# A change to a kernel

A Trainium2 kernel in raw Bass. Each change is traced through the code before it is run; then its result is given, and at the end why.

## The inputs

From the reference program:

~~~python
D_MODEL = 1024
BATCH = 1
SEQ = 512
DEPTH = 1
N_META = 16
RET_HEADS = 4
RET_QK_HEAD = 128
RET_V_HEAD = 256
RET_CHUNK = 128
ROPE_BASE = 10000.0
HY_WIDTH = D_MODEL
HY_SHORT_CONV = 3
HY_EMB_DIM = 33
HY_FILTER_ORDER = 64
HY_FAST_DECAY_PCT = 0.3
HY_SLOW_DECAY_PCT = 1.5
HY_DECAY_TARGET = 1e-2
N_EXPERTS = 16
EC_CAPACITY = 2
D_FF_EXPERT = 2 * D_MODEL
RMS_EPS = 1e-6
RET_QK_W = RET_HEADS * RET_QK_HEAD
RET_V_W = RET_HEADS * RET_V_HEAD
IN_SPLITS = (RET_QK_W, RET_QK_W, RET_V_W, RET_V_W, 3 * HY_WIDTH, D_MODEL, D_MODEL)
IN_PROJ_W = sum(IN_SPLITS)
kernel_name = 'hybrid_retention_hyena_ecmoe_encoder'
_drawn_inputs = setup_inputs
def setup_inputs(seed: int = 0) -> dict:
    key = jax.random.key(seed)
    ks = iter(jax.random.split(key, 40))
    f32 = jnp.float32
    L = DEPTH
    def nrm(shape, scale):
        return jax.random.normal(next(ks), shape, f32) * scale
    hh = jnp.arange(RET_HEADS, dtype=f32)
    decay_base = jnp.log(2.0 ** (5.0 + hh) - 1.0)
    return {
        'x': nrm((BATCH, SEQ, D_MODEL), 1.0),
        'meta_tokens': nrm((N_META, D_MODEL), 1.0),
        'norm1_g': 1.0 + nrm((L, D_MODEL), 0.01),
        'w_in': nrm((L, D_MODEL, IN_PROJ_W), D_MODEL ** -0.5),
        'ret_decay_fwd': decay_base[None] + nrm((L, RET_HEADS), 0.1),
        'ret_decay_bwd': decay_base[None] + nrm((L, RET_HEADS), 0.1),
        'ret_head_norm_g': 1.0 + nrm((L, RET_V_W), 0.01),
        'w_ret_out': nrm((L, RET_V_W, D_MODEL), RET_V_W ** -0.5),
        'hy_conv_w': nrm((L, HY_SHORT_CONV, 3 * HY_WIDTH), HY_SHORT_CONV ** -0.5),
        'hy_conv_b': nrm((L, 3 * HY_WIDTH), 0.01),
        'hy_filt_w1': nrm((L, HY_EMB_DIM, HY_FILTER_ORDER), HY_EMB_DIM ** -0.5),
        'hy_filt_b1': nrm((L, HY_FILTER_ORDER), 0.01),
        'hy_filt_w2': nrm((L, HY_FILTER_ORDER, HY_FILTER_ORDER), HY_FILTER_ORDER ** -0.5),
        'hy_filt_b2': nrm((L, HY_FILTER_ORDER), 0.01),
        'hy_filt_w3': nrm((L, HY_FILTER_ORDER, HY_FILTER_ORDER), HY_FILTER_ORDER ** -0.5),
        'hy_filt_b3': nrm((L, HY_FILTER_ORDER), 0.01),
        'hy_filt_freq': 1.0 + nrm((L, HY_FILTER_ORDER), 0.01),
        'hy_filt_w4': nrm((L, HY_FILTER_ORDER, 2 * HY_WIDTH), 0.1 * HY_FILTER_ORDER ** -0.5),
        'hy_skip': nrm((L, HY_WIDTH), 1.0),
        'w_hy_out': nrm((L, HY_WIDTH, D_MODEL), HY_WIDTH ** -0.5),
        'w_o': nrm((L, D_MODEL, D_MODEL), D_MODEL ** -0.5),
        'norm2_g': 1.0 + nrm((L, D_MODEL), 0.01),
        'w_router': nrm((L, D_MODEL, N_EXPERTS), D_MODEL ** -0.5),
        'w_exp_gate': nrm((L, N_EXPERTS, D_MODEL, D_FF_EXPERT), D_MODEL ** -0.5),
        'w_exp_up': nrm((L, N_EXPERTS, D_MODEL, D_FF_EXPERT), D_MODEL ** -0.5),
        'w_exp_down': nrm((L, N_EXPERTS, D_FF_EXPERT, D_MODEL), D_FF_EXPERT ** -0.5),
        'final_norm_g': 1.0 + nrm((D_MODEL,), 0.01),
    }
def setup_inputs(seed=0):
    import zlib
    import numpy as np
    out = dict(_drawn_inputs(seed))
    spreads = {}
    factors = {'norm1_g': 4.359,
     'ret_head_norm_g': 64.0,
     'hy_conv_b': 5.168,
     'hy_filt_b1': 8.0,
     'hy_filt_b2': 8.0,
     'hy_filt_b3': 8.0,
     'hy_filt_freq': 8.0,
     'norm2_g': 40.832,
     'final_norm_g': 31.413}
    for name, (base, spread) in spreads.items():
        noise = np.random.default_rng([zlib.crc32(name.encode()), seed]).standard_normal(out[name].shape)
        drawn = base * np.exp(spread * noise) if base else spread * noise
        out[name] = __import__('jax').numpy.asarray(drawn.astype(out[name].dtype))
    for name, factor in factors.items():
        out[name] = (out[name] * factor).astype(out[name].dtype)
    return out
~~~

## The kernel

This version passes the check below. Parts that the changes do not touch are left out, as marked.

~~~python
from contextlib import ExitStack
import concourse.bass as bass
from concourse import mybir
F32 = mybir.dt.float32
F16 = mybir.dt.float16
U32 = mybir.dt.uint32
ALU = mybir.AluOpType
ACT = mybir.ActivationFunctionType
AX_X = mybir.AxisListType.X
D, SEQ, NMETA, HEADS, DK, DV = 1024, 512, 16, 4, 128, 256
T = SEQ + NMETA
E, FF = 16, 2048
CAP = 2 * T // E
ROUNDS = -(-CAP // 8)
GR = -(-CAP // 32)
EPS = 1e-6
KD = D // 128
TS = [(0, NMETA)] + [(NMETA + 128 * i, 128) for i in range(SEQ // 128)]
NT = len(TS)
CUT = TS[3][0]
P0 = 512 - CUT
CW = 256
HALF = 512
UW = TS[-1][0] + T
U0 = TS[-1][0]
W_S = 2.0 ** 8
Z_S = 2.0 ** -2
F_S = 2.0 ** 6
G_S = 2.0 ** -8
YA_S = 2.0 ** -4
YB_S = 2.0 ** -6
MIX_S = 2.0 ** -4
MAGIC = 1.5 * 2.0 ** 23
TWO_PI = 6.283185307179586
PI_HI = 6.28125
PI_LO = TWO_PI - PI_HI
PI_IN = 3.1415925
C_G1, C_RG, C_CW, C_CB, C_SK, C_DF, C_DB, C_WR, N_PAR = 0, 8, 16, 88, 112, 120, 124, 128, 256
C_TOK, C_EPS, N_CON = 0, 5, 8
F_W1, F_W2, F_W3, F_B, F_FQ, N_FP = 0, 64, 128, 192, 195, 196
def chunk_list():
    out = []
    for hf in range(2):
        for part in (1, 2, 0):
            out += [("w_in", 3072 + D * part + HALF * hf + CW * c) for c in range(2)]
    out += [("w_in", CW * c) for c in range(4)]
    out += [("w_in", 1024 + CW * c) for c in range(4)]
    out += [("w_in", 2048 + CW * c) for c in range(4)]
    for c in range(4):
        out += [("w_in", 6144 + CW * c), ("w_ret_out", CW * c)]
    for c in range(4):
        out += [("w_in", 7168 + CW * c), ("w_hy_out", CW * c)]
    out += [("w_o", CW * c) for c in range(4)]
    return out
CHUNKS = chunk_list()
NCH = len(CHUNKS)
C_Q, C_V, C_GR, C_A, C_B, C_O = 12, 16, 20, 24, 32, 40
MOE_CH = 12
SLOTS = 6
def job_list():
    jobs = []
    def add(name, sem, count):
        jobs.append((name, sem, count))
# ... lines 64 to 122 left out
JOBS = job_list()
AT = {name: n for n, (name, _, _) in enumerate(JOBS)}
NJ = len(JOBS)
LAST_JOB = []
# ... lines 127 to 143 left out
SEMS = ("consts filt_params dft_fwd dft_inv win tables rows2 h_tok h_again g_rows moe_consts out_stored "
# ... lines 145 to 148 left out
        "dec_exp dec_ln dec_neg mask_arg mask_ready rot_mul rot_a rot_ready v_evac sc_ready sq_ready rms_root rms_inv "
        "silu_ready og_ready yain_prod yain_hi yain_split gate_ready mix_a mix_b mix_sum mix_hi mix_split h_add "
        "rms2_sq rms2_root rms2_inv xn2_ready xt_evac lg_zero logits_in lg_sub lg_exp lg_aff work_in "
        "idx_found xn2_hi xn2_lo cols_in blk_ready idx_row sel_ready xe_done xcur_pad chain "
        "xcur_ready chunk_used st_ready silu_g hid_ready hidt_done hidt_ready ye_act ye_dve scat_done moe_add "
        "fin_sq fin_root fin_inv fin_ready").split()
def build(nc, A, out):
    ctx = ExitStack()
    with ctx:
        base = (nc.sbuf_base + 63) // 64 * 64
        SM, XN, YA, YB = 0, 4096, 4096 + 21120, 4096 + 2 * 21120
        RAW = YB + 16896
        SPL = RAW + 24576
        TOP = SPL + 24576
        END = TOP + SLOTS * 16384
        ctx.enter_context(nc.sbuf_tensor("arena", [128, (END + base - nc.sbuf_base) // 4 + 8], F32))
        def sb(name, shape, dt, off):
            return nc.alloc_sbuf_tensor_at(name, shape, dt, offset=base + off)
        S = {n: ctx.enter_context(nc.semaphore("s_" + n)) for n in SEMS}
        raw_in = [ctx.enter_context(nc.semaphore(f"s_raw_in{i}")) for i in range(3)]
        slot_in = [ctx.enter_context(nc.semaphore(f"s_slot_in{i}")) for i in range(SLOTS)]
        ps_all = ctx.enter_context(nc.psum_tensor("ps_all", [128, 4096], F32))
        par = sb("par", [128, N_PAR], F32, SM)
        con = sb("con", [128, N_CON], F32, SM + 1024)
        ident = sb("ident", [128, 128], F32, SM + 1056)
# ... lines 174 to 194 left out
        st = sb("st", [CAP, SEQ], F32, YB)
        ye = sb("ye", [CAP, D], F32, YB + 2048)
        junk2 = sb("junk2", [128, D], F32, YB + 2048 + 4096)
        hidt = sb("hidt", [128, GR, 4, 128], F32, YB + 2048 + 8192)
        xcur = sb("xcur", [128, KD, 32 * GR], F32, XN)
        sel = sb("sel", [128, NT, CAP], F16, XN + 3072)
        hid = sb("hid", [128, GR, 512], F32, XN + 4096)
        hg = sb("hg", [128, GR, 512], F32, XN + 4096 + 6144)
        raw = [sb(f"raw{i}", [128, KD, CW], F32, RAW + 8192 * i) for i in range(3)]
        wsp = [sb(f"wsp{i}", [128, 2, KD, CW], F16, SPL + 8192 * i) for i in range(3)]
        g2b = sb("g2b", [128, D], F32, RAW)
# ... lines 206 to 210 left out
        xn2p = sb("xn2p", [128, NT, 2, D], F16, SPL)
        work = sb("work", [E, T], F32, SPL + 20480)
        slot = [sb(f"slot{i}", [128, 4096], F32, TOP + 16384 * i) for i in range(SLOTS)]
        upad = [sb(f"upad{i}", [128, T + 2], F32, TOP + 2144 * i) for i in range(2)]
        acc = [sb(f"acc{i}", [128, T], F32, TOP + 4288 + 2112 * i) for i in range(2)]
        zt_c = sb("zt_c", [128, 4, T], F32, TOP + 8512)
        fp_ = sb("filt_sum_parts", [128, NT, 2, HALF], F16, TOP + 16960)
# ... lines 218 to 247 left out
        def pair(n, a=0, b=1024, p=128):
            q = n % 4
            return ps_all[0:p, 1024 * q + a:1024 * q + b]
        def full(n, p0=0, p1=128):
            q = n % 4
            return ps_all[p0:p1, 1024 * q + P0:1024 * q + P0 + T]
        def dram(ap):
            return ap
        w = {k: A[k][0].rearrange("(k p) n -> p k n", p=128) for k in ("w_in", "w_ret_out", "w_hy_out", "w_o")}
        w_gate, w_up, w_down = A["w_exp_gate"][0], A["w_exp_up"][0], A["w_exp_down"][0]
        def moe_src(e, c):
            if c < 8:
                q = c % 4
                m = w_gate if c < 4 else w_up
                return m[e].rearrange("(p k) n -> p k n", k=KD)[:, 2 * q:2 * q + 2, :]
            return w_down[e].rearrange("(j p s) n -> j p s n", j=4, s=4)[c - 8]
        def moe_dst(c):
            s = slot[c % SLOTS][:, :]
            return s.rearrange("p (k n) -> p k n", k=2 if c < 8 else 4)
# ... lines 267 to 271 left out
            def load_chunk(n):
                if n >= 3:
                    sp.wait_ge(S["raw_lo"], n - 2)
                name, c0 = CHUNKS[n]
                sp.dma_start(raw[n % 3][:, :, :], w[name][:, :, c0:c0 + CW]).then_inc(raw_in[n % 3], 16)
            def load_first(c):
                sp.dma_start(moe_dst(c), moe_src(0, c)).then_inc(slot_in[c], 16)
# ... lines 279 to 309 left out
            def load(e, c, used):
                if c != 8:
                    sp.wait_ge(S["chunk_used"], used + 1 if c == 7 else used)
                sp.dma_start(moe_dst(c), moe_src(e, c)).then_inc(slot_in[c % SLOTS], 16)
# ... lines 314 to 360 left out
        def _(act):
# ... lines 362 to 366 left out
            def raw_hi(n):
                if n >= NCH:
                    return
                act.wait_ge(raw_in[n % 3], 16 * (n // 3 + 1))
                if n >= 3:
                    act.wait_ge(S["tile_done"], LAST_JOB[n - 3] + 1)
                nc.scalar.activation(wsp[n % 3][:, 0, :, :], raw[n % 3][:, :, :], ACT.Copy, scale=W_S).then_inc(S["raw_hi"], 1)
# ... lines 374 to 385 left out
            def sine(l):
                act.wait_ge(S["filt_red"], l + 1)
                nc.scalar.activation(hdn[:, :], farg[:, :], ACT.Sin).then_inc(S["sin_ready"], 1)
            def u_evac(u):
                hf, r = divmod(u, 12)
                part, i = divmod(r, 4)
                j = AT[("U", hf, (1, 2, 0).index((1, 2, 0)[part]), i)]
                ct = (8, 16, 0)[part] + 4 * hf + i
                act.wait_ge(S["tile_done"], j + 1)
                if u >= 2:
                    act.wait_ge(S["u_used"], u - 1)
                nc.scalar.activation(upad[u % 2][:, 1:T + 1], full(j), ACT.Copy, scale=1.0 / W_S).then_inc(S["u_evac"], 1)
                nc.scalar.activation(acc[u % 2][:, :], full(j), ACT.Identity, scale=cw[:, ct:ct + 1],
                                     bias=par[:, C_CB + ct:C_CB + ct + 1]).then_inc(S["u_evac"], 1)
# ... lines 400 to 466 left out
            for c in range(4):
                raw_hi(C_GR + 2 + c)
                for j in (2 * c, 2 * c + 1):
# ... lines 470 to 473 left out
                    act.wait_ge(S["yain_prod"], j + 1)
                    nc.scalar.activation(yain[:, j, 0, :], tb[j % 2][:, :], ACT.Copy).then_inc(S["yain_hi"], 1)
            for c in range(4):
                raw_hi(C_A + 2 + 2 * c)
                for j in (2 * c, 2 * c + 1):
                    act.wait_ge(S["tile_done"], AT[("GA", j)] + 1)
                    if j >= 2:
                        act.wait_ge(S["mix_a"], j - 1)
                    nc.scalar.activation(sgt[j % 2][:, :], full(AT[("GA", j)]), ACT.Sigmoid, scale=1.0 / W_S).then_inc(S["gate_ready"], 1)
                raw_hi(C_A + 3 + 2 * c)
            for c in range(4):
                raw_hi(C_B + 2 + 2 * c)
                for j in (2 * c, 2 * c + 1):
# ... lines 487 to 489 left out
                    else:
                        act.wait_ge(S["mix_a"], KD)
                    nc.scalar.activation(sgt[j % 2][:, :], full(AT[("GB", j)]), ACT.Sigmoid, scale=1.0 / W_S).then_inc(S["gate_ready"], 1)
                raw_hi(C_B + 3 + 2 * c)
                for j in (2 * c, 2 * c + 1):
                    act.wait_ge(S["mix_sum"], j + 1)
                    nc.scalar.activation(mixp[:, j, 0, :], tb[j % 2][:, :], ACT.Copy).then_inc(S["mix_hi"], 1)
            raw_hi(C_O + 2)
            raw_hi(C_O + 3)
            for k, (_, p) in enumerate(TS):
# ... lines 500 to 503 left out
                act.wait_ge(S["rms2_sq"], k + 1)
                nc.scalar.activation(root[0:p, k:k + 1], ss[0:p, k:k + 1], ACT.Sqrt, bias=eps[0:p, :], scale=1.0 / D).then_inc(S["rms2_root"], 1)
            for k, (_, p) in enumerate(TS):
                act.wait_ge(S["xn2_ready"], k + 1)
                if k == 0:
                    act.wait_ge(S["tile_done"], AT[("WO", 3, NT - 1)] + 1)
                nc.scalar.activation(xn2p[0:p, k, 0, :], xn2[0:p, k, :], ACT.Copy).then_inc(S["xn2_hi"], 1)
            for j in range(KD):
                act.wait_ge(S["tile_done"], AT[("XT", j)] + 1)
                nc.scalar.activation(xn2t[:, j, :], full(AT[("XT", j)]), ACT.Copy).then_inc(S["xt_evac"], 1)
            act.wait_ge(S["lg_sub"], 1)
            nc.scalar.activation(lgs[:, :, :], lgs[:, :, :], ACT.Exp).then_inc(S["lg_exp"], 1)
            def evac_x(e):
                act.wait_ge(S["xe_done"], e + 1)
                for b in range(2):
                    src = ps_all[:, 3072 + 512 * b:3072 + 512 * b + 4 * CAP].rearrange("p (k c) -> p k c", k=4)
                    nc.scalar.activation(xcur[:, 4 * b:4 * b + 4, 0:CAP], src, ACT.Copy).then_inc(S["xcur_ready"], 1)
            act.wait_ge(S["xcur_pad"], 1)
            evac_x(0)
            def moe(e, last):
                act.wait_ge(S["chunk_used"], e * MOE_CH + 4)
                nc.scalar.activation(hg[:, :, :].rearrange("p g n -> p (g n)"), ps_all[:, 0:512 * GR], ACT.Silu).then_inc(S["silu_g"], 1)
                if not last:
                    act.wait_ge(S["chunk_used"], e * MOE_CH + 8)
                    evac_x(e + 1)
                act.wait_ge(S["hidt_done"], e + 1)
                nc.scalar.activation(hidt[:, :, :, :].rearrange("p g s c -> p (g s c)"), ps_all[:, 0:512 * GR], ACT.Copy).then_inc(S["hidt_ready"], 1)
                act.wait_ge(S["chunk_used"], e * MOE_CH + 12)
                for g in range(GR):
                    r = min(32, CAP - 32 * g)
                    for nq in range(2):
                        nc.scalar.activation(ye[32 * g:32 * g + r, 256 * nq:256 * nq + 256],
                                             ps_all[32 * nq:32 * nq + r, 1536 + 512 * g:1792 + 512 * g], ACT.Copy).then_inc(S["ye_act"], 1)
            with act.Fori(0, E - 1) as e:
                moe(e, False)
            moe(E - 1, True)
            for k in range(1, NT):
                act.wait_ge(S["moe_add"], (E - 1) * 4 + k)
                if k > 1:
                    act.wait_ge(S["fin_sq"], k - 1)
                nc.scalar.activation(junk2[:, :], h[:, k, :], ACT.Square, accum_out=ss[:, k:k + 1]).then_inc(S["fin_sq"], 1)
                act.wait_ge(S["fin_sq"], k)
                nc.scalar.activation(root[:, k:k + 1], ss[:, k:k + 1], ACT.Sqrt, bias=eps, scale=1.0 / D).then_inc(S["fin_root"], 1)
        @block.vector
        def _(dve):
            chain = [0]
            def link(ins):
                chain[0] += 1
                ins.then_inc(S["chain"], 1)
                dve.wait_ge(S["chain"], chain[0])
            def raw_lo(n):
                if n >= NCH:
                    return
                dve.wait_ge(S["raw_hi"], n + 1)
                nc.vector.scalar_tensor_tensor(wsp[n % 3][:, 1, :, :], raw[n % 3][:, :, :], W_S, wsp[n % 3][:, 0, :, :],
                                               ALU.mult, ALU.subtract).then_inc(S["raw_lo"], 1)
            for i in range(2):
                nc.vector.memset(upad[i][:, 0:1], 0.0).then_inc(S["border"], 1)
                nc.vector.memset(upad[i][:, T + 1:T + 2], 0.0).then_inc(S["border"], 1)
            dve.wait_ge(S["consts"], 48)
            nc.vector.tensor_scalar(cw[:, :], par[:, C_CW + 24:C_CW + 48], 1.0 / W_S, None, ALU.mult).then_inc(S["conv_w"], 1)
            link(nc.vector.tensor_scalar(rgs[:, :], par[:, C_RG:C_RG + 8], YA_S, None, ALU.mult))
            dve.wait_ge(S["rms1_root"], 2)
# ... lines 567 to 696 left out
            def og(hh):
                dve.wait_ge(S["rms_root"], hh + 1)
                link(nc.vector.reciprocal(rs[:, hh, :], rs[:, hh, :]))
                for j2 in range(2):
                    c = 2 * hh + j2
                    nc.vector.scalar_tensor_tensor(qk[:, hh + 4 * j2, :], qk[:, hh + 4 * j2, :], rgs[:, c:c + 1], rs[:, hh, :],
                                                   ALU.mult, ALU.mult).then_inc(S["og_ready"], 1)
# ... lines 704 to 738 left out
                    nc.vector.scalar_tensor_tensor(tb[j % 2][:, :], full(AT[("YB", j)]), MIX_S / (W_S * YB_S), sgt[j % 2][:, :],
                                                   ALU.mult, ALU.mult).then_inc(S["mix_b"], 1)
# ... lines 741 to 746 left out
            for c in range(4):
                if c == 1:
                    raw_lo(C_O + 3)
                for k, (_, p) in enumerate(TS):
                    j = AT[("WO", c, k)]
                    hc = h[0:p, k, CW * c:CW * c + CW]
                    dve.wait_ge(S["tile_done"], j + 1)
                    nc.vector.scalar_tensor_tensor(hc, pair(j, 0, CW, p), 1.0 / (W_S * MIX_S), hc, ALU.mult, ALU.add).then_inc(S["h_add"], 1)
            dve.wait_ge(S["g_rows"], 32)
            for k, (_, p) in enumerate(TS):
# ... lines 757 to 761 left out
            for k, (_, p) in enumerate(TS):
                dve.wait_ge(S["xn2_hi"], k + 1)
                nc.vector.tensor_tensor(xn2p[0:p, k, 1, :], xn2[0:p, k, :], xn2p[0:p, k, 0, :], ALU.subtract).then_inc(S["xn2_lo"], 1)
            link(nc.vector.memset(lgs[:, 0, :], 0.0))
            j = AT[("L",)]
# ... lines 767 to 771 left out
            nc.vector.tensor_tensor(lgs[:, :, :], lgs[:, :, :], lmax[:, :].unsqueeze(2).to_broadcast([128, NT, E]),
                                    ALU.subtract).then_inc(S["lg_sub"], 1)
            dve.wait_ge(S["lg_exp"], 1)
            link(nc.vector.tensor_reduce(lsum[:, :], lgs[:, :, :], AX_X, ALU.add))
# ... lines 776 to 782 left out
            for r in range(ROUNDS):
# ... lines 784 to 786 left out
                if r < ROUNDS - 1:
                    link(nc.vector.match_replace(work[:, :], v8, work[:, :], -1.0))
            nc.vector.tensor_copy(idxf[:, :], idxu[:, :]).then_inc(S["idx_found"], 1)
            dve.wait_ge(S["idx_found"], 1)
            dve.wait_ge(S["moe_consts"], 32)
            nc.vector.tensor_tensor(blki[:, :, :], idxf[:, 0:CAP].unsqueeze(1).to_broadcast([E, E, CAP]),
                                    blk[:, :].rearrange("p (e c) -> p e c", e=E), ALU.mult).then_inc(S["blk_ready"], 1)
            dve.wait_ge(S["xt_evac"], KD)
            dve.wait_ge(S["xn2_lo"], NT)
            nc.vector.memset(xcur[:, :, :], 0.0).then_inc(S["xcur_pad"], 1)
            j = AT[("C",)]
            dve.wait_ge(S["tile_done"], j + 1)
            nc.vector.tensor_copy(cols[:, :], pair(j, 0, 2 * E, CAP)).then_inc(S["cols_in"], 1)
            for i in range(2):
                j = AT[("R", i)]
                dve.wait_ge(S["tile_done"], j + 1)
                nc.vector.tensor_copy(idxb[:, T * i:T * i + T], full(j)).then_inc(S["idx_row"], 1)
            dve.wait_ge(S["cols_in"], 1)
            dve.wait_ge(S["idx_row"], 2)
            def select(e):
                for k, (_, p) in enumerate(TS):
                    nc.vector.tensor_scalar(sel[0:p, k, :], idxb[0:p, bass.ds(e * CAP, CAP)], con[0:p, C_TOK + k:C_TOK + k + 1], None,
                                            ALU.is_equal).then_inc(S["sel_ready"], 1)
            select(0)
            def moe(e, last):
                if not isinstance(e, int) or e:
                    dve.wait_ge(S["scat_done"], e * 4)
                nc.vector.tensor_scalar(st[:, :], iota[0:CAP, NMETA:T], cols[:, bass.ds(e, 1)], cols[:, bass.ds(e + E, 1)],
                                        ALU.is_equal, ALU.mult).then_inc(S["st_ready"], 1)
                if not last:
                    dve.wait_ge(S["xe_done"], e + 1)
                    select(e + 1)
                dve.wait_ge(S["silu_g"], e + 1)
                dve.wait_ge(S["chunk_used"], e * MOE_CH + 8)
                nc.vector.tensor_tensor(hid[:, :, :].rearrange("p g n -> p (g n)"), ps_all[:, 512 * GR:1024 * GR],
                                        hg[:, :, :].rearrange("p g n -> p (g n)"), ALU.mult).then_inc(S["hid_ready"], 1)
                dve.wait_ge(S["chunk_used"], e * MOE_CH + 12)
                for g in range(GR):
                    r = min(32, CAP - 32 * g)
                    for nq in range(2, 4):
                        nc.vector.tensor_copy(ye[32 * g:32 * g + r, 256 * nq:256 * nq + 256],
                                              ps_all[32 * nq:32 * nq + r, 1536 + 512 * g:1792 + 512 * g]).then_inc(S["ye_dve"], 1)
                for k in range(1, NT):
                    dve.wait_ge(S["scat_done"], e * 4 + k)
                    b = (3072, 0)[k % 2]
                    nc.vector.tensor_tensor(h[:, k, :], ps_all[:, b:b + D], h[:, k, :], ALU.add).then_inc(S["moe_add"], 1)
            with dve.Fori(0, E - 1) as e:
                moe(e, False)
            moe(E - 1, True)
            for k in range(1, NT):
# ... lines 837 to 841 left out
        def _(pe):
            def begin(name):
                n = AT[name]
                if n >= 4:
                    _, sem, count = JOBS[n - 4]
                    pe.wait_ge(S[sem], count)
                return n
            def end(ins):
                ins.then_inc(S["tile_done"], 1)
            def wide(n, p, terms):
                for i, (l, r) in enumerate(terms):
                    for a, b, c in ((0, CUT, P0), (CUT, T, 512)):
                        last = nc.tensor.matmul(pair(n, c, c + b - a, p), l, r[:, a:b],
                                                start=i == 0, stop=i == len(terms) - 1)
                return last
            def three(l, r):
                return [(l[0], r[0]), (l[0], r[1]), (l[1], r[0])]
            def project(n, c, i, src):
                ws = wsp[c % 3]
                terms = []
                for k in range(KD):
                    terms += three([ws[:, q, k, 128 * i:128 * i + 128] for q in range(2)], [src[:, k, q, :] for q in range(2)])
                return wide(n, 128, terms)
            def tokens(n, c, k, src):
                s0, p = TS[k]
                ws = wsp[c % 3]
                i = 0
                for kk in range(KD):
                    for l, r in three([src[:, kk, q, s0:s0 + p] for q in range(2)], [ws[:, q, kk, :] for q in range(2)]):
                        last = nc.tensor.matmul(pair(n, 0, CW, p), l, r, start=i == 0, stop=i == 3 * KD - 1)
                        i += 1
                return last
            def chunk(c):
                pe.wait_ge(S["raw_lo"], c + 1)
                pe.wait_ge(S["raw_hi"], c + 1)
            def filt(l):
                if l == 0:
                    pe.wait_ge(S["filt_params"], 48)
                    n = begin(("H", 0))
                    end(wide(n, 64, [(fpar[0:33, F_W1:F_W1 + 64], feat[:, :])]))
                else:
                    pe.wait_ge(S["sin_ready"], l)
                    n = begin(("H", l))
                    f = (F_W1, F_W2, F_W3)[l]
                    end(wide(n, 64, [(fpar[:, f:f + 64], hdn[:, :])]))
# ... lines 887 to 916 left out
                    def spectrum(n, f, srcs):
                        f0, fp = TS[f]
                        for a in range(2):
                            i = 0
                            for k, (s0, p) in enumerate(TS):
                                for l, r in three([dft_f[0:p, k, 2 * a + q, f0:f0 + fp] for q in range(2)],
                                                  [srcs[a][0:p, k, q, :] for q in range(2)]):
                                    last = nc.tensor.matmul(pair(n, 512 * a, 512 * a + 512, fp), l, r, start=i == 0, stop=i == 3 * NT - 1)
                                    i += 1
                        return last
# ... lines 927 to 1028 left out
            n = begin(("C",))
            pe.wait_ge(S["idx_found"], 1)
            for a, src in enumerate((idxf, vals)):
                last = nc.tensor.transpose(pair(n, E * a, E * a + E, CAP), src[:, 0:CAP], ident[0:E, 0:E])
            end(last)
            pe.wait_ge(S["blk_ready"], 1)
            flat = blki[:, :, :].rearrange("p e c -> p (e c)")
            for i in range(2):
                n = begin(("R", i))
                end(wide(n, 128, [(ones[0:E, :], flat[:, T * i:T * i + T])]))
            pe.wait_ge(S["idx_row"], 2)
            def gather(e):
                pe.wait_ge(S["sel_ready"], (e + 1) * NT)
                for kk in range(KD):
                    c = 3072 + 512 * (kk // 4) + CAP * (kk % 4)
                    for k, (_, p) in enumerate(TS):
                        for q in range(2):
                            last = nc.tensor.matmul(ps_all[:, c:c + CAP], xn2p[0:p, k, q, kk:kk + KD * 127 + 1:KD], sel[0:p, k, :],
                                                    start=k == 0 and q == 0, stop=k == NT - 1 and q == 1)
                last.then_inc(S["xe_done"], 1)
            pe.wait_ge(S["xn2_lo"], NT)
            pe.wait_ge(S["xn2_hi"], NT)
            gather(0)
            def moe(e, last_one):
                later = not isinstance(e, int) or e
                pe.wait_ge(S["xcur_ready"], e * 2 + 2)
                if later:
                    pe.wait_ge(S["moe_add"], e * 4)
                for c in range(MOE_CH):
                    if c == 4 and later:
                        pe.wait_ge(S["ye_act"], e * 2 * GR)
                        pe.wait_ge(S["ye_dve"], e * 2 * GR)
                    if c == 8:
                        if not last_one:
                            gather(e + 1)
                        pe.wait_ge(S["hid_ready"], e + 1)
                        for g in range(GR):
                            for s in range(4):
                                last = nc.tensor.transpose(ps_all[:, 512 * g + 128 * s:512 * g + 128 * s + 128],
                                                           hid[:, g, s:s + 4 * 127 + 1:4], ident[:, :])
                        last.then_inc(S["hidt_done"], 1)
                        pe.wait_ge(S["hidt_ready"], e + 1)
                    pe.wait_ge(slot_in[c % SLOTS], e * 32 + 16 * (c // SLOTS + 1))
                    ws = moe_dst(c)
                    if c < 8:
                        for kk in range(2):
                            k = 2 * (c % 4) + kk
                            for g in range(GR):
                                b = 512 * (GR * (c // 4) + g)
                                for j in range(4):
                                    last = nc.tensor.matmul(ps_all[32 * j:32 * j + 32, b:b + 512], xcur[:, k, 32 * g:32 * g + 32],
                                                            ws[:, kk, 512 * j:512 * j + 512], start=k == 0, stop=k == KD - 1)
                    else:
                        j = c - 8
                        for s in range(4):
                            for g in range(GR):
                                b = 1536 + 512 * g
                                for nq in range(4):
                                    last = nc.tensor.matmul(ps_all[32 * nq:32 * nq + 32, b:b + 256], hidt[:, g, s, 32 * j:32 * j + 32],
                                                            ws[:, s, 256 * nq:256 * nq + 256], start=j == 0 and s == 0, stop=j == 3 and s == 3)
                    last.then_inc(S["chunk_used"], 1)
                pe.wait_ge(S["ye_act"], e * 2 * GR + 2 * GR)
                pe.wait_ge(S["ye_dve"], e * 2 * GR + 2 * GR)
                pe.wait_ge(S["st_ready"], e + 1)
                if not last_one:
                    pe.wait_ge(S["xcur_ready"], e * 2 + 4)
                for k in range(1, NT):
                    b = (3072, 0)[k % 2]
                    if k > 2:
                        pe.wait_ge(S["moe_add"], e * 4 + k - 2)
                    for n in range(2):
                        last = nc.tensor.matmul(ps_all[:, b + 512 * n:b + 512 * n + 512], st[:, 128 * (k - 1):128 * k],
                                                ye[:, 512 * n:512 * n + 512], start=True, stop=True)
                    last.then_inc(S["scat_done"], 1)
            moe(0, False)
            with pe.Fori(1, E - 1) as e:
# ... lines 1105 to 1109 left out
    def tiles(a):
        o = np.zeros((128, NT) + a.shape[1:], a.dtype)
        for k, (s0, p) in enumerate(TS):
            o[:p, k] = a[s0:s0 + p]
        return o
# ... lines 1115 to 1118 left out
        hi = a.astype(np.float16)
# ... lines 1120 to 1149 left out
def kernel(**inputs):
# ... lines 1151 to 1155 left out
    def by_feature(x):
        return x.reshape(-1, 128).T
# ... lines 1158 to 1164 left out
    w1 = np.zeros((64, 64), f32)
# ... lines 1166 to 1174 left out
    for n, x in arrays.items():
        x = np.ascontiguousarray(x)
        feeds[f"in_{n}"] = x
        aps[n] = nc.dram_tensor(f"in_{n}", x.shape, mb.dt.from_np(x.dtype), kind="ExternalInput").ap()
    out = nc.dram_tensor("out", (1, SEQ, D), F32, kind="ExternalOutput").ap()
# ... lines 1180 to 1183 left out
~~~

## The check

Each version is built for the chip and then run in the instruction-level simulator with its race detector on. The run must end, and the outputs must be finite and agree with the reference within bounds. A version can fail by a data race, a semaphore race, a deadlock, NaN or inf, wrong values, a read of memory that it has not written, or a refusal by the build. The simulator fills memory that was never written with NaN and refuses most reads of bytes that still belong to an earlier tile.

## Change 1, to the kernel above

~~~diff
--- before.py
+++ after.py
@@ -3,6 +3,7 @@
 from concourse import mybir
 F32 = mybir.dt.float32
 F16 = mybir.dt.float16
+BF16 = mybir.dt.bfloat16
 U32 = mybir.dt.uint32
 ALU = mybir.AluOpType
 ACT = mybir.ActivationFunctionType
@@ -12,7 +13,6 @@
 E, FF = 16, 2048
 CAP = 2 * T // E
 ROUNDS = -(-CAP // 8)
-GR = -(-CAP // 32)
 EPS = 1e-6
 KD = D // 128
 TS = [(0, NMETA)] + [(NMETA + 128 * i, 128) for i in range(SEQ // 128)]
@@ -30,6 +30,7 @@
 YA_S = 2.0 ** -4
 YB_S = 2.0 ** -6
 MIX_S = 2.0 ** -4
+HID_S = 2.0 ** -6
 MAGIC = 1.5 * 2.0 ** 23
 TWO_PI = 6.283185307179586
 PI_HI = 6.28125
@@ -55,6 +56,7 @@
 CHUNKS = chunk_list()
 NCH = len(CHUNKS)
 C_Q, C_V, C_GR, C_A, C_B, C_O = 12, 16, 20, 24, 32, 40
+AHEAD = 3
 MOE_CH = 12
 SLOTS = 6
 def job_list():
@@ -149,8 +151,8 @@
         "dec_exp dec_ln dec_neg mask_arg mask_ready rot_mul rot_a rot_ready v_evac sc_ready sq_ready rms_root rms_inv "
         "silu_ready og_ready yain_prod yain_hi yain_split gate_ready mix_a mix_b mix_sum mix_hi mix_split h_add "
         "rms2_sq rms2_root rms2_inv xn2_ready xt_evac lg_zero logits_in lg_sub lg_exp lg_aff work_in "
-        "idx_found xn2_hi xn2_lo cols_in blk_ready idx_row sel_ready xe_done xcur_pad chain "
-        "xcur_ready chunk_used st_ready silu_g hid_ready hidt_done hidt_ready ye_act ye_dve scat_done moe_add "
+        "idx_found xn2_hi xn2_lo cols_in blk_ready idx_row sel_ready xe_done chain w_scaled w_split xcur_hi xcur_lo "
+        "chunk_used st_ready silu_g hid_ready hidt_done hidt_hi hidt_lo ye_ready scat_done moe_add "
         "fin_sq fin_root fin_inv fin_ready").split()
 def build(nc, A, out):
     ctx = ExitStack()
@@ -195,11 +197,11 @@
         st = sb("st", [CAP, SEQ], F32, YB)
         ye = sb("ye", [CAP, D], F32, YB + 2048)
         junk2 = sb("junk2", [128, D], F32, YB + 2048 + 4096)
-        hidt = sb("hidt", [128, GR, 4, 128], F32, YB + 2048 + 8192)
-        xcur = sb("xcur", [128, KD, 32 * GR], F32, XN)
+        hidt = sb("hidt", [128, 2, 16, CAP], F16, YB + 2048 + 8192)
+        xcur = sb("xcur", [128, 2, KD, CAP], F16, XN)
         sel = sb("sel", [128, NT, CAP], F16, XN + 3072)
-        hid = sb("hid", [128, GR, 512], F32, XN + 4096)
-        hg = sb("hg", [128, GR, 512], F32, XN + 4096 + 6144)
+        hid = sb("hid", [CAP, FF], F32, XN + 4096)
+        hg = sb("hg", [CAP, FF], F32, XN + 4096 + 8192)
         raw = [sb(f"raw{i}", [128, KD, CW], F32, RAW + 8192 * i) for i in range(3)]
         wsp = [sb(f"wsp{i}", [128, 2, KD, CW], F16, SPL + 8192 * i) for i in range(3)]
         g2b = sb("g2b", [128, D], F32, RAW)
@@ -211,6 +213,8 @@
         xn2p = sb("xn2p", [128, NT, 2, D], F16, SPL)
         work = sb("work", [E, T], F32, SPL + 20480)
         slot = [sb(f"slot{i}", [128, 4096], F32, TOP + 16384 * i) for i in range(SLOTS)]
+        slot_hi = [sb(f"slot_hi{i}", [128, 4096, 2], BF16, TOP + 16384 * i) for i in range(SLOTS)]
+        slot_lo = [sb(f"slot_lo{i}", [128, 4096, 2], F16, TOP + 16384 * i) for i in range(SLOTS)]
         upad = [sb(f"upad{i}", [128, T + 2], F32, TOP + 2144 * i) for i in range(2)]
         acc = [sb(f"acc{i}", [128, T], F32, TOP + 4288 + 2112 * i) for i in range(2)]
         zt_c = sb("zt_c", [128, 4, T], F32, TOP + 8512)
@@ -516,24 +520,39 @@
             def evac_x(e):
                 act.wait_ge(S["xe_done"], e + 1)
                 for b in range(2):
-                    src = ps_all[:, 3072 + 512 * b:3072 + 512 * b + 4 * CAP].rearrange("p (k c) -> p k c", k=4)
-                    nc.scalar.activation(xcur[:, 4 * b:4 * b + 4, 0:CAP], src, ACT.Copy).then_inc(S["xcur_ready"], 1)
-            act.wait_ge(S["xcur_pad"], 1)
+                    src = ps_all[:, 512 * b:512 * b + 4 * CAP].rearrange("p (k c) -> p k c", k=4)
+                    nc.scalar.activation(xcur[:, 0, 4 * b:4 * b + 4, :], src, ACT.Copy).then_inc(S["xcur_hi"], 1)
+            def scale(e, c):
+                act.wait_ge(slot_in[c % SLOTS], e * 32 + 16 * (c // SLOTS + 1))
+                nc.scalar.activation(slot[c % SLOTS][:, :], slot[c % SLOTS][:, :], ACT.Copy, scale=W_S).then_inc(S["w_scaled"], 1)
+            act.wait_ge(S["xn2_lo"], NT)
             evac_x(0)
+            for c in range(AHEAD):
+                scale(0, c)
             def moe(e, last):
+                for c in range(AHEAD, 7):
+                    scale(e, c)
                 act.wait_ge(S["chunk_used"], e * MOE_CH + 4)
-                nc.scalar.activation(hg[:, :, :].rearrange("p g n -> p (g n)"), ps_all[:, 0:512 * GR], ACT.Silu).then_inc(S["silu_g"], 1)
+                nc.scalar.activation(hg[:, :], ps_all[0:CAP, 0:FF], ACT.Silu, scale=1.0 / W_S).then_inc(S["silu_g"], 1)
+                for c in range(7, 10):
+                    scale(e, c)
                 if not last:
                     act.wait_ge(S["chunk_used"], e * MOE_CH + 8)
                     evac_x(e + 1)
-                act.wait_ge(S["hidt_done"], e + 1)
-                nc.scalar.activation(hidt[:, :, :, :].rearrange("p g s c -> p (g s c)"), ps_all[:, 0:512 * GR], ACT.Copy).then_inc(S["hidt_ready"], 1)
+                for b in range(3):
+                    t0, t1 = 7 * b, min(16, 7 * b + 7)
+                    act.wait_ge(S["hidt_done"], e * 3 + b + 1)
+                    nc.scalar.activation(hidt[:, 0, t0:t1, :].rearrange("p t c -> p (t c)"),
+                                         ps_all[:, 1024 + 512 * b:1024 + 512 * b + CAP * (t1 - t0)], ACT.Copy, scale=HID_S).then_inc(S["hidt_hi"], 1)
+                scale(e, 10)
+                scale(e, 11)
+                if not last:
+                    scale(e + 1, 0)
                 act.wait_ge(S["chunk_used"], e * MOE_CH + 12)
-                for g in range(GR):
-                    r = min(32, CAP - 32 * g)
-                    for nq in range(2):
-                        nc.scalar.activation(ye[32 * g:32 * g + r, 256 * nq:256 * nq + 256],
-                                             ps_all[32 * nq:32 * nq + r, 1536 + 512 * g:1792 + 512 * g], ACT.Copy).then_inc(S["ye_act"], 1)
+                nc.scalar.activation(ye[:, :], ps_all[0:CAP, 2560:3584], ACT.Copy, scale=1.0 / (W_S * HID_S)).then_inc(S["ye_ready"], 1)
+                if not last:
+                    for c in range(1, AHEAD):
+                        scale(e + 1, c)
             with act.Fori(0, E - 1) as e:
                 moe(e, False)
             moe(E - 1, True)
@@ -792,8 +811,6 @@
             nc.vector.tensor_tensor(blki[:, :, :], idxf[:, 0:CAP].unsqueeze(1).to_broadcast([E, E, CAP]),
                                     blk[:, :].rearrange("p (e c) -> p e c", e=E), ALU.mult).then_inc(S["blk_ready"], 1)
             dve.wait_ge(S["xt_evac"], KD)
-            dve.wait_ge(S["xn2_lo"], NT)
-            nc.vector.memset(xcur[:, :, :], 0.0).then_inc(S["xcur_pad"], 1)
             j = AT[("C",)]
             dve.wait_ge(S["tile_done"], j + 1)
             nc.vector.tensor_copy(cols[:, :], pair(j, 0, 2 * E, CAP)).then_inc(S["cols_in"], 1)
@@ -808,28 +825,51 @@
                     nc.vector.tensor_scalar(sel[0:p, k, :], idxb[0:p, bass.ds(e * CAP, CAP)], con[0:p, C_TOK + k:C_TOK + k + 1], None,
                                             ALU.is_equal).then_inc(S["sel_ready"], 1)
             select(0)
+            def split_x(e):
+                for b in range(2):
+                    dve.wait_ge(S["xcur_hi"], e * 2 + b + 1)
+                    src = ps_all[:, 512 * b:512 * b + 4 * CAP].rearrange("p (k c) -> p k c", k=4)
+                    nc.vector.tensor_tensor(xcur[:, 1, 4 * b:4 * b + 4, :], src, xcur[:, 0, 4 * b:4 * b + 4, :], ALU.subtract).then_inc(S["xcur_lo"], 1)
+            def split_w(e, c):
+                i = c % SLOTS
+                dve.wait_ge(S["w_scaled"], e * MOE_CH + c + 1)
+                nc.vector.tensor_tensor(slot_lo[i][:, :, 0], slot[i][:, :], slot_hi[i][:, :, 1], ALU.subtract).then_inc(S["w_split"], 1)
+            split_x(0)
+            for c in range(AHEAD):
+                split_w(0, c)
             def moe(e, last):
-                if not isinstance(e, int) or e:
-                    dve.wait_ge(S["scat_done"], e * 4)
                 nc.vector.tensor_scalar(st[:, :], iota[0:CAP, NMETA:T], cols[:, bass.ds(e, 1)], cols[:, bass.ds(e + E, 1)],
                                         ALU.is_equal, ALU.mult).then_inc(S["st_ready"], 1)
                 if not last:
                     dve.wait_ge(S["xe_done"], e + 1)
                     select(e + 1)
+                for c in range(AHEAD, 10):
+                    split_w(e, c)
                 dve.wait_ge(S["silu_g"], e + 1)
                 dve.wait_ge(S["chunk_used"], e * MOE_CH + 8)
-                nc.vector.tensor_tensor(hid[:, :, :].rearrange("p g n -> p (g n)"), ps_all[:, 512 * GR:1024 * GR],
-                                        hg[:, :, :].rearrange("p g n -> p (g n)"), ALU.mult).then_inc(S["hid_ready"], 1)
-                dve.wait_ge(S["chunk_used"], e * MOE_CH + 12)
-                for g in range(GR):
-                    r = min(32, CAP - 32 * g)
-                    for nq in range(2, 4):
-                        nc.vector.tensor_copy(ye[32 * g:32 * g + r, 256 * nq:256 * nq + 256],
-                                              ps_all[32 * nq:32 * nq + r, 1536 + 512 * g:1792 + 512 * g]).then_inc(S["ye_dve"], 1)
+                for b in range(2):
+                    w0, w1 = 1024 * b, 1024 * b + 1024
+                    nc.vector.scalar_tensor_tensor(hid[:, w0:w1], ps_all[0:CAP, 2048 + w0:2048 + w1], 1.0 / W_S, hg[:, w0:w1],
+                                                   ALU.mult, ALU.mult).then_inc(S["hid_ready"], 1)
+                if not last:
+                    split_x(e + 1)
+                for b in range(3):
+                    t0, t1 = 7 * b, min(16, 7 * b + 7)
+                    dve.wait_ge(S["hidt_hi"], e * 3 + b + 1)
+                    nc.vector.scalar_tensor_tensor(hidt[:, 1, t0:t1, :].rearrange("p t c -> p (t c)"),
+                                                   ps_all[:, 1024 + 512 * b:1024 + 512 * b + CAP * (t1 - t0)], HID_S,
+                                                   hidt[:, 0, t0:t1, :].rearrange("p t c -> p (t c)"), ALU.mult, ALU.subtract).then_inc(S["hidt_lo"], 1)
+                split_w(e, 10)
+                split_w(e, 11)
+                if not last:
+                    split_w(e + 1, 0)
                 for k in range(1, NT):
                     dve.wait_ge(S["scat_done"], e * 4 + k)
-                    b = (3072, 0)[k % 2]
+                    b = (1024, 0)[k % 2]
                     nc.vector.tensor_tensor(h[:, k, :], ps_all[:, b:b + D], h[:, k, :], ALU.add).then_inc(S["moe_add"], 1)
+                if not last:
+                    for c in range(1, AHEAD):
+                        split_w(e + 1, c)
             with dve.Fori(0, E - 1) as e:
                 moe(e, False)
             moe(E - 1, True)
@@ -1040,7 +1080,7 @@
             def gather(e):
                 pe.wait_ge(S["sel_ready"], (e + 1) * NT)
                 for kk in range(KD):
-                    c = 3072 + 512 * (kk // 4) + CAP * (kk % 4)
+                    c = 512 * (kk // 4) + CAP * (kk % 4)
                     for k, (_, p) in enumerate(TS):
                         for q in range(2):
                             last = nc.tensor.matmul(ps_all[:, c:c + CAP], xn2p[0:p, k, q, kk:kk + KD * 127 + 1:KD], sel[0:p, k, :],
@@ -1049,51 +1089,60 @@
             pe.wait_ge(S["xn2_lo"], NT)
             pe.wait_ge(S["xn2_hi"], NT)
             gather(0)
+            def three_w(dst, l, w0, n, i, first, last):
+                hi, lo = slot_hi[i][:, w0:w0 + n, 1], slot_lo[i][:, w0:w0 + n, 0]
+                nc.tensor.matmul(dst, l[0], hi, start=first, stop=False)
+                nc.tensor.matmul(dst, l[0], lo, start=False, stop=False)
+                return nc.tensor.matmul(dst, l[1], hi, start=False, stop=last)
             def moe(e, last_one):
                 later = not isinstance(e, int) or e
-                pe.wait_ge(S["xcur_ready"], e * 2 + 2)
+                pe.wait_ge(S["xcur_lo"], e * 2 + 2)
+                pe.wait_ge(S["xcur_hi"], e * 2 + 2)
                 if later:
                     pe.wait_ge(S["moe_add"], e * 4)
                 for c in range(MOE_CH):
+                    i = c % SLOTS
                     if c == 4 and later:
-                        pe.wait_ge(S["ye_act"], e * 2 * GR)
-                        pe.wait_ge(S["ye_dve"], e * 2 * GR)
+                        pe.wait_ge(S["ye_ready"], e)
                     if c == 8:
                         if not last_one:
+                            pe.wait_ge(S["silu_g"], e + 1)
                             gather(e + 1)
-                        pe.wait_ge(S["hid_ready"], e + 1)
-                        for g in range(GR):
-                            for s in range(4):
-                                last = nc.tensor.transpose(ps_all[:, 512 * g + 128 * s:512 * g + 128 * s + 128],
-                                                           hid[:, g, s:s + 4 * 127 + 1:4], ident[:, :])
-                        last.then_inc(S["hidt_done"], 1)
-                        pe.wait_ge(S["hidt_ready"], e + 1)
-                    pe.wait_ge(slot_in[c % SLOTS], e * 32 + 16 * (c // SLOTS + 1))
-                    ws = moe_dst(c)
+                        for b in range(3):
+                            if b < 2:
+                                pe.wait_ge(S["silu_g"], e + 1)
+                                if b == 0:
+                                    pe.wait_ge(S["hid_ready"], e * 2 + 1)
+                                else:
+                                    pe.wait_ge(S["hid_ready"], e * 2 + 2)
+                            for t in range(7 * b, min(16, 7 * b + 7)):
+                                j, s = divmod(t, 4)
+                                dst = 1024 + 512 * b + CAP * (t - 7 * b)
+                                last = nc.tensor.transpose(ps_all[:, dst:dst + CAP], hid[:, 512 * j + s:512 * j + s + 4 * 127 + 1:4], ident[0:CAP, 0:CAP])
+                            last.then_inc(S["hidt_done"], 1)
+                        pe.wait_ge(S["hidt_hi"], e * 3 + 3)
+                        pe.wait_ge(S["hidt_lo"], e * 3 + 3)
+                    pe.wait_ge(S["w_split"], e * MOE_CH + c + 1)
                     if c < 8:
                         for kk in range(2):
                             k = 2 * (c % 4) + kk
-                            for g in range(GR):
-                                b = 512 * (GR * (c // 4) + g)
-                                for j in range(4):
-                                    last = nc.tensor.matmul(ps_all[32 * j:32 * j + 32, b:b + 512], xcur[:, k, 32 * g:32 * g + 32],
-                                                            ws[:, kk, 512 * j:512 * j + 512], start=k == 0, stop=k == KD - 1)
+                            l = [xcur[:, q, k, :] for q in range(2)]
+                            for j in range(4):
+                                b = 2048 * (c // 4) + 512 * j
+                                last = three_w(ps_all[0:CAP, b:b + 512], l, FF * kk + 512 * j, 512, i, k == 0, k == KD - 1)
                     else:
-                        j = c - 8
                         for s in range(4):
-                            for g in range(GR):
-                                b = 1536 + 512 * g
-                                for nq in range(4):
-                                    last = nc.tensor.matmul(ps_all[32 * nq:32 * nq + 32, b:b + 256], hidt[:, g, s, 32 * j:32 * j + 32],
-                                                            ws[:, s, 256 * nq:256 * nq + 256], start=j == 0 and s == 0, stop=j == 3 and s == 3)
+                            t = 4 * (c - 8) + s
+                            l = [hidt[:, q, t, :] for q in range(2)]
+                            for n in range(2):
+                                last = three_w(ps_all[0:CAP, 2560 + 512 * n:3072 + 512 * n], l, D * s + 512 * n, 512, i, t == 0, t == 15)
                     last.then_inc(S["chunk_used"], 1)
-                pe.wait_ge(S["ye_act"], e * 2 * GR + 2 * GR)
-                pe.wait_ge(S["ye_dve"], e * 2 * GR + 2 * GR)
+                pe.wait_ge(S["ye_ready"], e + 1)
                 pe.wait_ge(S["st_ready"], e + 1)
                 if not last_one:
-                    pe.wait_ge(S["xcur_ready"], e * 2 + 4)
+                    pe.wait_ge(S["xcur_lo"], e * 2 + 4)
                 for k in range(1, NT):
-                    b = (3072, 0)[k % 2]
+                    b = (1024, 0)[k % 2]
                     if k > 2:
                         pe.wait_ge(S["moe_add"], e * 4 + k - 2)
                     for n in range(2):
~~~

### Trace

1. The diff, hunk by hunk.
 - Constants: `BF16`, `HID_S`, `AHEAD = 3` are added, `GR` goes.
 - Semaphores: `xcur_pad`, `xcur_ready`, `hidt_ready`, `ye_act`, `ye_dve` go; `w_scaled w_split xcur_hi xcur_lo hidt_hi hidt_lo ye_ready` come.
 - SBUF: `hidt`, `xcur`, `hid`, `hg` change shape; `slot_hi` and `slot_lo` alias the slots.
 - ACT: `evac_x` reads banks 0 and 1; in-place `scale`; one Silu over banks 0-3; `hidt` in three parts; one `ye` copy from banks 5 and 6.
 - DVE: the xcur memset with its wait goes; `split_x`, `split_w` and two-part `hid` come; the `scat_done` wait before `st` goes; `moe_add` uses base 1024 or 0.
 - PE: gather moves to banks 0 and 1; `three_w`; transposes go to banks 2-4; down goes to 2560:3584; scatter goes to banks 0-3.

2. Space. CAP = 66. `xcur` is 2*8*66*2 = 2112 bytes, below `sel` at 3072. `hid` covers XN+4096 to 12288 and `hg` reaches 20480, below YA at 21120. `hidt` is 2*16*66*2 = 4224 bytes from YB+10240 to 14464, inside 16896. `junk2` ends at YB+10240. Whether left-out tensors share XN+16384 to 20480 cannot be read from the printed lines.

3. Weight split. Does `slot_hi[:, :, 1]` hold the weight's high part? In each 4-byte word half 1 is the upper one, so it is a truncated bf16, written by DMA and then `scale`. `split_w` writes `slot - hi` as fp16 into half 0. The same instruction reads that full word, index for index. The tensor_tensor 2x mode needs 16-bit tensors throughout, and `slot` is fp32, so each element is read before its own low half is replaced. Scaled weights are about 8, up to about 45; residuals stay below 0.25, fine for fp16. Dropped terms are near 2^-19 relative. The values hold.

4. Operand rules. A bf16 operand 2 bytes past a word is legal by the Trainium skill's SBUF page on operand start alignment (element-size rule). Stationary [128, 66] fp16 meets moving [128, 512] bf16 or fp16. The skill does not say whether fp16 may meet bf16; neither is fp32, and no printed check refuses it. Every DVE instruction here has at most one PSUM input: `split_x`, `hid` and `hidt` pair PSUM with SBUF. Narrow outputs go to SBUF only.

5. Index match. `w_down` row is 512j + 4p + s; the transpose reads hid column `512 * j + s` with step 4 for t = 4j+s; the last end, 1536+3+509 = 2048, is in bounds. Down uses t = 4(c-8)+s at `D * s + 512 * n`, matching slot layout [4, 1024]. Gate/up uses `FF * kk + 512 * j`, layout [2, 2048]. Transpose groups are 7, 7 and 2 tiles; 7*66 = 462 fits a bank. Group 0 (t 0..6) reads columns below 1024, which `hid_ready` 2e+1 covers; group 1 waits for 2e+2.

6. Accumulation. For bank j the first matmul at k = 0 carries start, the next two do not, and the stop is on the third at k = 7. Each bank has one group, so the `first_mm` clearing of the bank hurts nothing. Gather packs four 66-column groups per bank, one after another, so a later start clears bits of finished groups only. Scales: Silu 1/256; `hid` 1/256; `HID_S` 1/64 keeps hid of some ten thousands within fp16; `1/(W_S * HID_S)` undoes both.

7. Banks for e = 0. Gather(0) writes 0 and 1 after `idx_row` 2, by which DVE has evacuated R and, earlier in its order, C. (job_list is left out.) Gate then overwrites 0-3 after `xcur_lo` and `xcur_hi` reach 2. Up takes 4-7 while Silu reads 0-3. At c = 8 `silu_g` 1 precedes gather(1) into 0 and 1, and `hid` reads 4-7 meanwhile. Transposes to bank 2 follow `silu_g` 1; group 2 in bank 4 follows `hid_ready` 2. For each group DVE reads only after ACT's `hidt_hi`, so the two never meet in a bank. Down in banks 5 and 6 waits for `hidt_lo` 3.

8. Scatter. k=1 writes banks 0 and 1: could expert 1's gather still be unread there? `xcur_lo` 4 closes that, and DVE's wait on `xcur_hi` carries ACT's read. k=2 uses banks 2 and 3, whose hidt reads are over. k=3 waits for `moe_add` 1, k=4 for 2. Expert 1's gate waits for `moe_add` 4, its up for `ye_ready` 1. At e = 7: `moe_add` 28, `ye_ready` 7, `hidt_lo` 24. At e = 15 no gather runs and `silu_g` 16 protects banks 0-3.

9. Removed waits. `st` for e is rewritten with no wait at its head. The preceding DVE iteration waited for `scat_done` (e-1)*4+4 = 4e, so PE's reads are over. The memset served padding columns that no longer exist. Is the first xcur write safe over xn2? ACT waits for `xn2_lo` NT and `xe_done` 1, and it saw every XT job's tile_done. `sel` follows DVE's `xt_evac` KD wait, its `xn2_hi` waits and its own earlier reads, with chained waits in between.

10. Progress. ACT at e=0 scales 0,1,2, then 3..6; chunk 6 needs slot 0 reloaded, hence chunk_used 1, which PE reaches with split 0. Silu needs chunk_used 4: splits 0..3 exist. Scales 7..9 refill slots 1..3, free by chunk_used 4. The load of c=7 waits `used + 1`, covering c=8's slot too. PE's chunks 4..7 need splits that DVE makes before waiting for `silu_g`. `select(1)` precedes them, so gather(1) can run. Then hid, hidt, 10, 11 and (1,0), whose slot 0 is free after chunk 6. The down pass needs nothing later. (1,1) and (1,2) come after `ye`, slots 1 and 2 having been used by chunks 7 and 8. No cycle appears.

11. Counts. `w_scaled` follows order 0..11 then (e+1,0..2), matching `e * MOE_CH + c + 1`; DVE keeps the same order. For `slot_in`, the next DMA on a slot follows chunk_used, which follows split and scale, hence ACT's wait; no two increments are in flight together.

12. SBUF reuse. `hg` for e is written after chunk_used 12e+4, past PE's `hid_ready` of e-1. `ye` waits for 12e+12, behind the earlier scatter. xcur for e+1 waits for 12e+8 on both ACT and DVE. hidt for e is written after PE passed the previous down pass.

13. Weighing. No fault was found. The riskiest access is scatter's k=1 write over the gathered banks, closed by `pe.wait_ge(S["xcur_lo"], e * 2 + 4)`; next is the in-place low-half write, closed by `w_split` before any PE read. Doubt stays with unseen aliases in XN and mixed fp16/bf16 operands. The forecast is a pass.

Verdict before the run: it passes the check (chance of passing: 82 in 100).

### Result

The version read memory that it had not written, or went out of bounds.

~~~text
RuntimeError: Attempt to read data for sbuf tensor slot_hi0_101 (id: 59) accessed memory that's potentially conflicting with
  - slot0_95 (line 168, 
~~~

## Trying a fix

The message refuses a read through `slot_hi0` (id 59) of bytes that belong to `slot0_95`; its `line 168` belongs to `slot0`, and the text is cut there. The weights enter through `moe_dst`, which names `slot`, and `scale` rewrites them through `slot`. `split_w` then reads half 1 of each word through `slot_hi[i][:, :, 1]`, a separate tensor that the change allocated at the same offset and that nothing ever writes. The bytes and numbers are those step 3 describes, but they are owned by another tensor. PE's `three_w` repeats that read. A repair must let the halves be read under the tensor that was written. Making both halves 16-bit views of `slot` cures every use in `split_w` and `three_w` at one place, and also keeps `slot_lo` writes from taking part of the slot's words.

~~~diff
--- before.py
+++ after.py
@@ -214,6 +214,6 @@
         work = sb("work", [E, T], F32, SPL + 20480)
         slot = [sb(f"slot{i}", [128, 4096], F32, TOP + 16384 * i) for i in range(SLOTS)]
-        slot_hi = [sb(f"slot_hi{i}", [128, 4096, 2], BF16, TOP + 16384 * i) for i in range(SLOTS)]
-        slot_lo = [sb(f"slot_lo{i}", [128, 4096, 2], F16, TOP + 16384 * i) for i in range(SLOTS)]
+        slot_hi = [s[:, :].bitcast(BF16).rearrange("p (n t) -> p n t", t=2) for s in slot]
+        slot_lo = [s[:, :].bitcast(F16).rearrange("p (n t) -> p n t", t=2) for s in slot]
         upad = [sb(f"upad{i}", [128, T + 2], F32, TOP + 2144 * i) for i in range(2)]
         acc = [sb(f"acc{i}", [128, T], F32, TOP + 4288 + 2112 * i) for i in range(2)]
~~~

DMA, `scale`, `split_w` and the matmuls now all name the one `slot` tensor, so no half has a foreign owner; addresses, counts and space stay as they were. The new risk is the view: `bitcast` has to turn 4096 words into 8192 halves along the last dimension for the rearrange to fit. The fp16 by bf16 matmuls and the later expert passes were also never reached. The view's form weighs most, yet a pass is more likely than not. Chance of passing: 72 in 100.

The patched version passed the check.

The run confirms that 16-bit views of `slot` are accepted and that no second fault follows in the simulator; the patched version was not run on a chip. The patch only quiets the check: addresses, dtypes, steps and waits are those of the failing version, so the program moves the same bytes. It gives up no overlap and no part of the change. Both `split_w` and `three_w` are mended by the two declarations.

## Why change 1 failed

The deciding rule is the check's own: most reads of bytes that still belong to another tensor are refused, whatever their address or value. Before the change the expert weights were loaded and read through `moe_dst`, so under one name.

By the printed code only the checker objects: `w_scaled` and `w_split` order the scale, the split and PE's reads, and the bf16 halves start on element-size multiples, as the Trainium skill's SBUF page requires. The order of the slot reloads rests on the calls of `load`, which are left out. The failing version was not run on a chip.

The trace in hindsight. Step 3 asked whether `slot_hi[:, :, 1]` holds the weight's high part and answered with "written by DMA and then `scale`", an argument about addresses. It assumed that a second tensor at the same offset may read what was written under the first one's name. Listing the writers by name would have shown the gap, and the statement of the check already says that most such reads are refused.

Step 13 named the in-place low-half write and closed it by `w_split`; ordering does not answer a question of ownership. Its two stated doubts, unseen aliases in XN and fp16 stationary against bf16 moving operands, did no harm in the simulator, since the patched version keeps both the XN layout and that mix.

To carry over. When a change adds a second tensor at an existing tensor's address to reinterpret its bytes, list who writes under the new name before its first read. If nobody has written the bytes that it reads under that name, this simulator refuses most such reads, while a `bitcast` view of the written tensor is accepted.
